# A change to a kernel

A Trainium2 kernel in Tile. Each change is traced through the code before it is run; then its result is given, and at the end why.

## The inputs

From the reference program:

~~~python
D_MODEL = 1024
BATCH = 1
SEQ = 256
DEPTH = 1
CHUNK = 64
GMLP_BLOCK = 128
GMLP_GROUPS = 4
GMLP_WIDTH = D_MODEL
GMLP_GROUP_DIM = GMLP_WIDTH // GMLP_GROUPS
SB_HEADS = 16
SB_HEAD_DIM = 64
SB_WIDTH = SB_HEADS * SB_HEAD_DIM
SB_QBLOCK = 128
D_FF = 2816
N_BRANCHES = 2
D_IN = 2 * GMLP_WIDTH + 3 * SB_WIDTH + N_BRANCHES * D_MODEL
EPS = 1e-6
DEPTH_2 = 2
N_MIXERS = 4
HEAD_DIM = 128
GLA_HEADS = 4
GLA_DK = D_MODEL // 2 // GLA_HEADS
GLA_DV = D_MODEL // GLA_HEADS
GLA_GATE_RANK = 16
GLA_GATE_NORMALIZER = 16.0
GLA_COLS = (GLA_HEADS * GLA_DK, GLA_HEADS * GLA_DK, GLA_HEADS * GLA_DV, GLA_HEADS * GLA_DV, GLA_GATE_RANK)
MOBA_HEADS = D_MODEL // HEAD_DIM
MOBA_BLOCK = 256
MOBA_TOPK = 3
MOBA_QCHUNK = 16
MOBA_COLS = (D_MODEL, D_MODEL, D_MODEL)
ROPE_THETA = 500000.0
ROPE_DIM = HEAD_DIM // 4
NEG_INF = -1e30
GDN_HEADS = D_MODEL // HEAD_DIM
GDN_DK = HEAD_DIM
GDN_WIDTH = GDN_HEADS * GDN_DK
GDN_CONV = 4
HGRN_HEADS = 8
HGRN_F_DIM = 128
def setup_inputs(seed=0):
    out = dict(first_inputs(seed))
    for name, value in second_inputs(seed + 1).items():
        if name != "x":
            out[name + "_2"] = value
    return out
def setup_inputs(seed=0):
    import zlib
    import numpy as np
    out = dict(_drawn_inputs(seed))
    spreads = {}
    factors = {'b_gate': 5.086,
     'gmlp_ln_g': 4.105,
     'gmlp_ln_b': 3.698,
     'ff2_norm': 2.933,
     'gla_b_gk_2': 8.0,
     'gla_norm_g_2': 8.0}
    for name, (base, spread) in spreads.items():
        noise = np.random.default_rng([zlib.crc32(name.encode()), seed]).standard_normal(out[name].shape)
        drawn = base * np.exp(spread * noise) if base else spread * noise
        out[name] = __import__('jax').numpy.asarray(drawn.astype(out[name].dtype))
    for name, factor in factors.items():
        out[name] = (out[name] * factor).astype(out[name].dtype)
    return out
~~~

## The kernel

This version passes the check below. Parts that the changes do not touch are left out, as marked.

~~~python
import math
from contextlib import ExitStack
import numpy as np
import concourse.bacc as bacc
import concourse.bass as bass
import concourse.tile as tile
from concourse import mybir
from concourse._compat import with_exitstack
from concourse.bass_utils import run_bass_kernel_spmd as _run
F32 = mybir.dt.float32
F32R = mybir.dt.float32r
I32 = mybir.dt.int32
AF = mybir.ActivationFunctionType
ALU = mybir.AluOpType
AX = mybir.AxisListType
PSUM = bass.MemoryType.PSUM
P = 128
T = 256
NTB = 2
D = 1024
KT = D // P
DFF = 2816
FC = 256
NFC = DFF // FC
ALPHA = (2.0 * 2) ** 0.25
RAW_BUFS, HI_BUFS = 3, 8
M2_BUFS, M1_BUFS = 10, 6
PSUM_BUFS = {"acc": 4, "wk": 2, "tp": 2}
SLOTS = 10
HELD = 3
WINDOW = 350
def unit_plan():
    plan = []
    def dense(name, cols=1024, c0=0):
        for c in range(c0, c0 + cols // 512):
            plan.append((name, c, 0))
            plan.append((name, c, 1))
    def ffn(tag):
        gu = lambda c: plan.extend([(tag + "gu", c, 0), (tag + "gu", c, 1)])
        gu(0)
        gu(1)
        d = 0
        for c in range(2, NFC):
            if NFC - d > HELD:
                plan.append((tag + "dn", d, 0))
                d += 1
            gu(c)
        while d < NFC:
            plan.append((tag + "dn", d, 0))
            d += 1
    ffn("f1")
    dense("win", 1024, 8)
    dense("win", 1024, 2)
    dense("win", 1024, 0)
    for c in range(2):
        dense("win", 512, 4 + c)
        dense("win", 512, 6 + c)
    dense("wba")
    dense("win", 1024, 10)
    dense("gbb", 2048)
    dense("wout")
    ffn("f2")
    dense("gin", 1024, 2)
    dense("gin", 512, 0)
    dense("gin", 512, 1)
    dense("gin", 1024, 4)
    dense("gout")
    ffn("f3")
    dense("min", 512, 0)
    dense("min", 512, 2)
    dense("min", 512, 1)
    dense("min", 512, 3)
    dense("min", 1024, 4)
    dense("mout")
    ffn("f4")
    return plan
class Rec:
    ENG = {"tensor": "PE", "scalar": "ACT", "vector": "DVE", "gpsimd": "POOL", "sync": "SP"}
    SETS = {AF.Exp: "natural_log_exp_and_others", AF.Ln: "natural_log_exp_and_others", AF.Gelu: "gelu_and_others",
            AF.Silu: "silu_and_others", AF.Sin: "silu_and_others", AF.Sigmoid: "sigmoid_and_others"}
    LAT = {("ACT", "DVE"): 142, ("DVE", "PE"): 205, ("PE", "ACT"): 197, ("DVE", "POOL"): 155, ("DVE", "ACT"): 128,
           ("DVE", "DVE"): 127, ("ACT", "ACT"): 145, ("PE", "DVE"): 196, ("ACT", "POOL"): 180, ("POOL", "PE"): 213,
           ("ACT", "PE"): 230, ("POOL", "DVE"): 60, ("POOL", "POOL"): 60, ("POOL", "ACT"): 130, ("PE", "PE"): 0}
    def __init__(self, nc):
        self.nc = nc
        self.shadow = bacc.Bacc("TRN2", target_bir_lowering=False, num_devices=1)
        self.ops = []
        self.tiles = {}
        self.acc = {}
        self.masks = {}
        self.cur = None
        for e in self.ENG:
            setattr(self, e, _Proxy(self, e))
    def tile(self, pool, shape, dt, tag, name, bufs):
        t = self.shadow.dram_tensor(f"v{len(self.tiles)}_{name}", tuple(shape), dt, kind="ExternalInput").ap()
        self.tiles[t.tensor.name] = {"tag": tag, "bufs": bufs, "psum": tag in PSUM_BUFS, "users": set(), "first": None,
                                     "make": lambda k: pool.tile(shape, dt, tag=f"{tag}{k}", name=name, bufs=1), "real": None}
        return t
    def real(self, v):
        if not isinstance(v, bass.AP) or v.tensor.name not in self.tiles:
            return v
        tl = self.tiles[v.tensor.name]
        if tl["real"] is None:
            t_ = tl["make"](tl["slot"])
            tl["real"] = {t_.dtype: t_.tensor}
            tl["tile"] = t_
        if v.dtype not in tl["real"]:
            tl["real"][v.dtype] = tl["tile"].bitcast(v.dtype).tensor
        return bass.AP(tensor=tl["real"][v.dtype], offset=v.offset, ap=[list(d) for d in v.ap])
    def group(self):
        return _Group(self)
    def region(self, ap):
        key = (ap.offset, tuple(ap.ap))
        if key not in self.masks:
# ... lines 115 to 203 left out
    def schedule(self):
# ... lines 205 to 226 left out
        def at(i):
            o = ops[i]
            return max([0.0] + [end[d] + lat(ops[d]["eng"], o["eng"]) for d in o["deps"]])
# ... lines 230 to 235 left out
        while len(order) < n:
# ... lines 237 to 285 left out
            for tn in tl_of[i]:
                left[tn] -= 1
                if left[tn] == 0:
                    tag = self.tiles[tn]["tag"]
                    free[tag].append((max(end[u] for u in self.tiles[tn]["users"]) + 200.0,
                                      self.tiles[tn]["slot"]))
            for k in succ[i]:
                need[k] -= 1
                if need[k] == 0:
                    ready[ops[k]["eng"]][k] = at(k)
            order.append(i)
            done[i] = True
        self.predicted = max(end)
        return order
    def emit(self, tc):
# ... lines 301 to 303 left out
        for i in self.schedule():
            o = self.ops[i]
            if o["set"] is not None and o["set"] != table:
                table = o["set"]
                self.nc.scalar.preload_act_table_set(table)
            first = None
            for e, method, args, kw in o["emit"]:
                ins = getattr(getattr(self.nc, e), method)(*[self.real(v) for v in args],
                                                           **{k: self.real(v) for k, v in kw.items()})
                first = first or ins
            for tn in o["allocs"]:
                key = (self.tiles[tn]["tag"], self.tiles[tn]["slot"])
                if key in holder:
                    tc.add_manual_dep(first.ins, holder[key].ins.name, info, reason="the order of a slot's tiles")
                holder[key] = first
class _Proxy:
    def __init__(self, rec, eng):
        self._rec, self._eng = rec, eng
    def __getattr__(self, method):
        return lambda *args, **kw: self._rec.call(self._eng, method, args, kw)
class _Group:
    def __init__(self, rec):
        self.rec = rec
    def __enter__(self):
        self.rec.cur = {"eng": None}
    def __exit__(self, *a_):
        self.rec.cur = None
@with_exitstack
def two_blocks(ctx: ExitStack, tc: tile.TileContext, a, out):
    nc = Rec(tc.nc)
    cp = ctx.enter_context(tc.tile_pool(name="consts", bufs=1))
    wp = ctx.enter_context(tc.tile_pool(name="weights", bufs=1))
    big = ctx.enter_context(tc.tile_pool(name="slots", bufs=SLOTS))
    wk = ctx.enter_context(tc.tile_pool(name="work", bufs=2))
    ps = ctx.enter_context(tc.tile_pool(name="psum", bufs=1, space=PSUM))
    plan = unit_plan()
    pos = [0]
    def unit(name, c, h):
        i = pos[0]
        assert plan[i] == (name, c, h), (plan[i], name, c, h)
        pos[0] += 1
        raw = nc.tile(wp, [P, 4, 512], F32, "raw", f"raw{i}", RAW_BUFS)
        nc.sync.dma_start(raw.rearrange("p a b -> p (a b)"), a["w"][i])
        hi, lo = [], []
        for j in range(2):
            h_ = nc.tile(wp, [P, 2, 512], F32R, "hi", f"hi{i}_{j}", HI_BUFS)
            l_ = nc.tile(wp, [P, 2, 512], F32R, "lo", f"lo{i}_{j}", HI_BUFS)
            split_copy(h_, l_, raw[:, 2 * j:2 * j + 2])
            hi += [h_[:, 0], h_[:, 1]]
            lo += [l_[:, 0], l_[:, 1]]
        return hi, lo
    def chunk(name, c):
        u0 = unit(name, c, 0)
        u1 = unit(name, c, 1)
        return [(u[0][k], u[1][k]) for u in (u0, u1) for k in range(4)]
    def mm3(o, l, r, start, stop):
        with nc.group():
            nc.tensor.matmul(o, l[0], r[0], start=start, stop=False)
            nc.tensor.matmul(o, l[0], r[1], start=False, stop=False)
            nc.tensor.matmul(o, l[1], r[0], start=False, stop=stop)
    n_ = [0]
    def nm(s):
        n_[0] += 1
        return f"{s}_{n_[0]}"
    def slot(shape, dt=F32):
        t_ = nc.tile(big, shape, dt, "slot", nm("slot"), SLOTS)
        return t_
    def bank(tag="wk"):
        t_ = nc.tile(ps, [P, 512], F32, tag, nm(tag), PSUM_BUFS[tag])
        return t_
    def m2(shape, dt=F32):
        t_ = nc.tile(wk, shape, dt, "m2", nm("m2"), M2_BUFS)
        return t_
    def m1(shape):
        t_ = nc.tile(wk, shape, F32, "m1", nm("m1"), M1_BUFS)
        return t_
    def small(n):
        t_ = nc.tile(wk, [P, n], F32, "small", nm("small"), 16)
        return t_
    def halves(x, n):
        return x.rearrange("p (a b) -> p a b", b=n)
    consts = nc.tile(cp, [P, 641], F32, "consts", "consts", 1)
    xr = slot([P, NTB, D])
    nc.sync.dma_start(xr[:, 0], a["x"][0:P])
    gvec = {}
    def vec(name, row=0):
        t_ = nc.tile(cp, [P, D], F32, "vec", nm("vec"), 2)
        src = a[name][row:row + 1, :]
        nc.sync.dma_start(t_, bass.AP(tensor=src.tensor, offset=src.offset, ap=[[0, P], [1, D]]))
        return t_
    ff1g = vec("vecs", 0)
    nc.sync.dma_start(consts, a["consts"])
    nc.sync.dma_start(xr[:, 1], a["x"][P:2 * P])
    ident = consts[:, 0:128]
    nupper = consts[:, 128:256]
    nones = consts[:, 256:384]
    reset = consts[:, 384:640]
    mhalf = consts[:, 640:641]
    def split_copy(hi, lo, src):
        nc.scalar.activation(hi, src, AF.Copy)
        nc.vector.tensor_tensor(lo, src, hi.bitcast(F32), op=ALU.subtract)
    def rstd(src, mul, eps):
        n = src.shape[-1]
        m = small(n)
        nc.vector.tensor_scalar(m, src, mul, eps, op0=ALU.mult, op1=ALU.add)
        r = small(n)
        nc.gpsimd.tensor_tensor(r, m, mhalf.to_broadcast([P, n]), op=ALU.pow)
        return r
    def pair():
        return slot([P, KT, T], F32R), slot([P, KT, T], F32R)
    def transpose_into(hl, src, tb, k0=0, n=8):
        for g in range(0, n, 4):
            m = min(4, n - g)
            pt = bank("tp")
            pv = halves(pt, P)
            for j in range(m):
                nc.tensor.transpose(pv[:, j], src[:, (g + j) * P:(g + j + 1) * P], ident)
            d = slice(k0 + g, k0 + g + m)
            t = slice(tb * P, tb * P + P)
            split_copy(hl[0][:, d, t], hl[1][:, d, t], pv[:, :m])
    def rms_scale(src, g, dst):
        sq = slot([P, D])
        ss = small(1)
        nc.scalar.activation(sq, src, AF.Square, accum_out=ss)
        r = rstd(ss, 1.0 / D, 1e-6)
        nc.vector.scalar_tensor_tensor(dst, src, r, g, op0=ALU.mult, op1=ALU.mult)
    def rms_T(hl, tb, g):
        xn = slot([P, D])
        rms_scale(xr[:, tb], g, xn)
        transpose_into(hl, xn, tb)
    def resid(tb, accs, s):
        for h in range(2):
            v = xr[:, tb, h * 512:(h + 1) * 512]
            nc.vector.scalar_tensor_tensor(v, accs[h], s, v, op0=ALU.mult, op1=ALU.add)
    def layernorm(tb, accs, g, b, dst):
        st = small(12)
        for h in range(2):
            v = xr[:, tb, h * 512:(h + 1) * 512]
            nc.vector.scalar_tensor_tensor(v, v, ALPHA, accs[h], op0=ALU.mult, op1=ALU.add)
            nc.vector.bn_stats(st[:, h * 6:h * 6 + 6], v)
        mv = small(2)
        nc.vector.bn_aggr(mv, st)
        r = rstd(mv[:, 1:2], 1.0, 1e-5)
        for h in range(2):
            s = slice(h * 512, (h + 1) * 512)
            nc.vector.scalar_tensor_tensor(xr[:, tb, s], xr[:, tb, s], mv[:, 0:1], g[:, s],
                                           op0=ALU.subtract, op1=ALU.mult)
            nc.vector.scalar_tensor_tensor(dst[:, s], xr[:, tb, s], r, b[:, s], op0=ALU.mult, op1=ALU.add)
    def xs(hl, kt, tb):
        return hl[0][:, kt, tb * P:(tb + 1) * P], hl[1][:, kt, tb * P:(tb + 1) * P]
    def form_a(hl, w, tb, o):
        for k in range(KT):
            mm3(o, xs(hl, k, tb), w[k], k == 0, k == KT - 1)
    def form_b(hl, w, n, o):
        for k in range(KT):
            c = slice(n * P, n * P + P)
            mm3(o, (w[k][0][:, c], w[k][1][:, c]), (hl[0][:, k], hl[1][:, k]), k == 0, k == KT - 1)
    def proj_out(hl, name, epilogue):
        c0 = chunk(name, 0)
        c1 = chunk(name, 1)
        acc = {}
        for tb in range(NTB):
            for h, c in enumerate((c0, c1)):
                acc[tb, h] = bank("acc")
                form_a(hl, c, tb, acc[tb, h])
            epilogue(tb, [acc[tb, 0], acc[tb, 1]])
    def ffn(tag, hl, epilogue, hook=None):
        ht = {}
        def new_ht(c):
            ht[c] = (m2([P, 2, T], F32R), m2([P, 2, T], F32R))
        def act(o, hh):
            sg = m1([P, FC])
            nc.scalar.activation(sg, o[:, 0:FC], AF.Silu)
            nc.vector.tensor_tensor(hh, sg, o[:, FC:2 * FC], op=ALU.mult)
        def hid():
            t_ = m1([P, FC])
            return t_
        acc = {(tb, h): None for tb in range(NTB) for h in range(2)}
        def down(c, u, tb):
            for k in range(2):
                l = (ht[c][0][:, k, tb * P:(tb + 1) * P], ht[c][1][:, k, tb * P:(tb + 1) * P])
                for h in range(2):
                    if acc[tb, h] is None:
                        acc[tb, h] = bank("acc")
                    mm3(acc[tb, h], l, (u[0][2 * k + h], u[1][2 * k + h]), c == 0 and k == 0,
                        c == NFC - 1 and k == 1)
        ws = [chunk(tag + "gu", 0), chunk(tag + "gu", 1)]
        new_ht(0)
        new_ht(1)
        for tb in range(NTB):
            for c in range(2):
                o = bank()
                form_a(hl, ws[c], tb, o)
                hh = hid()
                act(o, hh)
                transpose_into(ht[c], hh, tb, 0, 2)
        d = 0
        for c in range(2, NFC):
            if hook and c == 6:
                hook()
            if NFC - d > HELD:
                u = unit(tag + "dn", d, 0)
                for tb in range(NTB):
                    down(d, u, tb)
                d += 1
            w = chunk(tag + "gu", c)
            new_ht(c)
            for n in range(2):
                o = bank()
                form_b(hl, w, n, o[:, 0:FC])
                form_b(hl, w, 2 + n, o[:, FC:2 * FC])
                hh = hid()
                act(o, hh)
                split_copy(ht[c][0][:, n], ht[c][1][:, n], hh)
        us = [unit(tag + "dn", c, 0) for c in range(d, NFC)]
        for tb in range(NTB):
            for c, u in zip(range(d, NFC), us):
                down(c, u, tb)
            epilogue(tb, [acc[tb, 0], acc[tb, 1]])
    cc = nc.tile(cp, [P, NTB, 32], F32, "cc", "cc", 1)
    sn = nc.tile(cp, [P, NTB, 32], F32, "sn", "sn", 1)
    def rope_tables():
        MAGIC = 1.5 * 2.0 ** 23
        pi_ = nc.tile(cp, [P, NTB], I32, "posi", "posi", 1)
        nc.sync.dma_start(pi_, a["positions"])
        pf = nc.tile(cp, [P, NTB], F32, "posf", "posf", 1)
        nc.vector.tensor_copy(pf, pi_)
        fr = nc.tile(cp, [P, 16], F32, "freq", "freq", 1)
        nc.sync.dma_start(fr, a["freq"])
        def tl():
            t_ = nc.tile(wk, [P, NTB, 16], F32, "rope", nm("rope"), 6)
            return t_
        def to_int(dst, src, mul):
            nc.vector.tensor_scalar(dst, src, mul, MAGIC, op0=ALU.mult, op1=ALU.add)
            nc.vector.tensor_scalar(dst, dst, MAGIC, None, op0=ALU.subtract)
        def frac(dst, src):
            m = tl()
            nc.vector.tensor_scalar(m, src, MAGIC, None, op0=ALU.add)
            nc.vector.tensor_scalar(m, m, MAGIC, None, op0=ALU.subtract)
            nc.vector.tensor_tensor(dst, src, m, op=ALU.subtract)
        rem = tl()
        for tb in range(NTB):
            nc.vector.tensor_scalar(rem[:, tb], fr, pf[:, tb:tb + 1], None, op0=ALU.mult)
        turns = tl()
        from fractions import Fraction
        two_pi = Fraction(int(6283185307179586476925286766559005768394338798750211641949889), 10 ** 60)
        first = True
        for g in (21, 11, 1):
            n = tl()
            to_int(n, rem, 2.0 ** -g)
            nc.vector.scalar_tensor_tensor(rem, n, -(2.0 ** g), rem, op0=ALU.mult, op1=ALU.add)
            left = (Fraction(2 ** g) / two_pi) % 1
            for bits in (12, 24, 48):
# ... lines 557 to 560 left out
                if bits == 12:
                    frac(pr, pr)
                if first:
                    nc.vector.tensor_copy(turns, pr)
                    first = False
                else:
                    nc.vector.tensor_tensor(turns, turns, pr, op=ALU.add)
        nc.vector.scalar_tensor_tensor(turns, rem, 1.0 / (2.0 * math.pi), turns, op0=ALU.mult, op1=ALU.add)
        ang = tl()
        frac(ang, turns)
        nc.vector.tensor_scalar(ang, ang, -0.4999999, 0.4999999, op0=ALU.max, op1=ALU.min)
        nc.scalar.activation(sn[:, :, 16:32], ang, AF.Sin, scale=2.0 * math.pi)
        nc.vector.tensor_scalar(sn[:, :, 0:16], sn[:, :, 16:32], -1.0, None, op0=ALU.mult)
        cs = tl()
        nc.vector.tensor_scalar(cs, turns, 0.25, None, op0=ALU.add)
        frac(cs, cs)
        nc.vector.tensor_scalar(cs, cs, -0.4999999, 0.4999999, op0=ALU.max, op1=ALU.min)
        nc.scalar.activation(cc[:, :, 0:16], cs, AF.Sin, scale=2.0 * math.pi)
        nc.vector.tensor_copy(cc[:, :, 16:32], cc[:, :, 0:16])
    hl = pair()
    for tb in range(NTB):
        rms_T(hl, tb, ff1g)
    def epi_rms(hl_, g, s):
        def f(tb, accs):
            resid(tb, accs, s)
            rms_T(hl_, tb, g)
        return f
    mixg = vec("vecs", 1)
    hl2 = pair()
    ffn("f1", hl, epi_rms(hl2, mixg, 0.5), rope_tables)
    hl = hl2
    def mixer():
        lng = vec("vecs", 4)
        lnb = vec("vecs", 5)
        wm = m2([P, 4, P])
        nc.sync.dma_start(wm, a["wmT"])
        nc.gpsimd.memset(wm[64:128, :, 0:64], 0.0)
        bs = m2([P, 4, P])
        nc.sync.dma_start(bs, bass.AP(tensor=a["bs"].tensor, offset=a["bs"].offset, ap=[[0, P], [P, 4], [1, P]]))
        bg = nc.tile(cp, [P, 16], F32, "bg", "bg", 1)
        nc.sync.dma_start(bg, a["bgate"])
        vs = slot([P, NTB, D])
        ws = [chunk("win", 8), chunk("win", 9)]
        for tb in range(NTB):
            for c in range(2):
                o = bank()
                form_a(hl, ws[c], tb, o)
                nc.scalar.activation(vs[:, tb, c * 512:(c + 1) * 512], o, AF.Copy)
        vl = slot([P, NTB, D])
        for c in range(2):
            w = chunk("win", 2 + c)
            for tb in range(NTB):
                o = bank()
                form_a(hl, w, tb, o)
                d = vl[:, tb, c * 512:(c + 1) * 512]
                nc.scalar.activation(d, o, AF.Gelu)
# ... lines 617 to 622 left out
                for g in range(2):
                    dg = d[:, g * 256:(g + 1) * 256]
                    s = slice(c * 512 + g * 256, c * 512 + (g + 1) * 256)
                    nc.vector.scalar_tensor_tensor(dg, dg, mv[:, 2 * g:2 * g + 1], lng[:, s],
                                                   op0=ALU.subtract, op1=ALU.mult)
                    nc.vector.scalar_tensor_tensor(dg, dg, r[:, g:g + 1], lnb[:, s], op0=ALU.mult, op1=ALU.add)
        sm = slot([P, KT, T])
        for g in range(4):
            o = bank("acc")
            ov = o.rearrange("p (j n t) -> p j n t", j=2, n=2)
            for j in range(2):
                for n in range(2):
                    nc.tensor.matmul(ov[:, j, n], vl[:, n, (2 * g + j) * P:(2 * g + j + 1) * P], wm[:, g],
                                     start=True, stop=True)
            nc.vector.tensor_tensor(sm[:, 2 * g:2 * g + 2].rearrange("p j (n t) -> p (j n) t", n=2),
                                    halves(o, P), bs[:, g:g + 1, :].to_broadcast([P, 4, P]), op=ALU.add)
        ya = pair()
        for c in range(2):
            w = chunk("win", c)
            for n in range(0, 4, 2):
                o = bank()
                for j in range(2):
                    form_b(hl, w, n + j, o[:, j * T:(j + 1) * T])
                for j in range(2):
                    u = m1([P, FC])
                    nc.scalar.activation(u, o[:, j * T:(j + 1) * T], AF.Gelu)
                    k = c * 4 + n + j
                    y = m1([P, FC])
                    nc.vector.tensor_tensor(y, u, sm[:, k], op=ALU.mult)
                    split_copy(ya[0][:, k], ya[1][:, k], y)
        yb = pair()
        qT = slot([P, KT, T])
        kT = slot([P, KT, T])
        def heads(p):
            ws_ = []
            for b in range(2):
                r = slice(64 * b, 64 * b + 64)
                z = bank("acc")
                with nc.group():
                    nc.tensor.matmul(z[:, 0:256], kT[r, p, 0:128], qT[r, p, :], start=True, stop=True)
                    nc.tensor.matmul(z[:, 256:384], kT[r, p, 128:256], qT[r, p, 128:256], start=False, stop=True,
                                     skip_group_check=True)
                e = m2([P, 384])
                nc.scalar.activation(e, z[:, 0:384], AF.Abs)
                nc.scalar.activation(e, e, AF.Exp, scale=-1.0)
                nc.scalar.activation(e, e, AF.Ln, bias=1.0)
                sp = m2([P, 384])
                nc.vector.scalar_tensor_tensor(sp, z[:, 0:384], 0.0, e, op0=ALU.max, op1=ALU.add)
                spd = bass_diag(sp)
                nc.gpsimd.affine_select(spd, spd, pattern=[[0, 2], [1, P]], compare_op=ALU.is_gt, fill=0.0,
                                        base=0, channel_multiplier=-1)
                with nc.group():
                    nc.tensor.matmul(z[:, 0:256], nupper, sp[:, 0:256], start=False, stop=False,
                                     skip_group_check=True)
                    nc.tensor.matmul(z[:, 128:256], nones, sp[:, 256:384], start=False, stop=True,
                                     skip_group_check=True)
                    nc.tensor.matmul(z[:, 256:384], nupper, sp[:, 256:384], start=False, stop=True,
                                     skip_group_check=True)
                w = m2([P, 384])
                nc.scalar.activation(w, z[:, 0:384], AF.Exp)
                wd = bass_diag(w)
                nc.gpsimd.affine_select(wd, wd, pattern=[[0, 2], [1, P]], compare_op=ALU.is_gt, fill=0.0,
                                        base=0, channel_multiplier=-1)
                ws_.append(w)
            ob = bank("acc")
            with nc.group():
                for j, cols, sc in ((0, slice(0, 256), slice(0, 256)), (1, slice(128, 256), slice(256, 384))):
                    for b in range(2):
                        v = slice((2 * p + b) * 64, (2 * p + b) * 64 + 64)
                        nc.tensor.matmul(ob[64 * b:64 * b + 64, cols], vs[:, j, v], ws_[b][:, sc], start=j == 0,
                                         stop=j == 1, skip_group_check=True)
            split_copy(yb[0][:, p], yb[1][:, p], ob[:, 0:256])
        def qk(c, between):
            for dst, base, s in ((qT, 4, 0.125), (kT, 6, 1.0)):
                w = chunk("win", base + c)
                for n in range(0, 4, 2):
                    o = bank()
                    for j in range(2):
                        form_b(hl, w, n + j, o[:, j * T:(j + 1) * T])
                    k = c * 4 + n
                    nc.scalar.activation(dst[:, k:k + 2].rearrange("p a b -> p (a b)"), o, AF.Copy, scale=s)
                    if between:
                        between.pop(0)()
        def heads_of(c):
            return [lambda p=p: heads(p) for p in range(4 * c, 4 * c + 4)]
        qk(0, [])
        qk(1, heads_of(0))
        ma = slot([P, KT, T])
        todo = heads_of(1)
        for c in range(2):
            w = chunk("wba", c)
            for n in range(0, 4, 2):
                o = bank()
                for j in range(2):
                    form_b(ya, w, n + j, o[:, j * T:(j + 1) * T])
                k = c * 4 + n
                nc.scalar.activation(ma[:, k:k + 2].rearrange("p a b -> p (a b)"), o, AF.Copy)
                todo.pop(0)()
        for c in range(2):
            w = chunk("win", 10 + c)
            for n in range(4):
                k = c * 4 + n
                o = bank()
                form_b(hl, w, n, o[:, 0:T])
                g = m1([P, T])
                nc.scalar.activation(g, o[:, 0:T], AF.Sigmoid, bias=bg[:, k:k + 1])
                nc.vector.tensor_tensor(ma[:, k], ma[:, k], g, op=ALU.mult)
        mg = pair()
        for c in range(4):
            w = chunk("gbb", c)
            for n in range(2):
                k = 2 * c + n
                o = bank()
                form_b(hl, w, n, o[:, 0:T])
                form_b(yb, w, 2 + n, o[:, T:2 * T])
                g = m1([P, T])
                nc.scalar.activation(g, o[:, 0:T], AF.Sigmoid, bias=bg[:, 8 + k:9 + k])
                m = m1([P, T])
                nc.vector.tensor_tensor(m, g, o[:, T:2 * T], op=ALU.mult)
                nc.vector.tensor_tensor(m, m, ma[:, k], op=ALU.add)
                split_copy(mg[0][:, k], mg[1][:, k], m)
        return mg
    def bass_diag(t_):
        return t_[:, 0:384].rearrange("p (a b) -> p a b", b=P)[:, 0:3:2]
    mg = mixer()
    ff2g = vec("vecs", 2)
    hl = pair()
# ... lines 750 to 752 left out
    def epi_final(tb, accs):
        resid(tb, accs, 0.5)
        rms_scale(xr[:, tb], fing, xr[:, tb])
        transpose_into(hl2, xr[:, tb], tb)
    ffn("f2", hl, epi_final)
    hl = hl2
    def epi_ln(hl_, g, b):
        def f(tb, accs):
            layernorm(tb, accs, g, b, xr[:, tb])
            transpose_into(hl_, xr[:, tb], tb)
        return f
    def gla():
        H = 4
        gkw = nc.tile(cp, [P, KT, 16], F32, "gkw", "gkw", 1)
        nc.sync.dma_start(gkw, a["gkin"])
        gkhl = slot([P, 2, KT, P], F32R)
        gkh, gkl = gkhl[:, 0], gkhl[:, 1]
        nc.gpsimd.memset(gkh.bitcast(F32), 0.0)
        nc.gpsimd.memset(gkl.bitcast(F32), 0.0)
        split_copy(gkh[:, :, 0:16], gkl[:, :, 0:16], gkw)
        wgk = m2([16, 512])
        nc.sync.dma_start(wgk, a["wgk"])
        bgk = nc.tile(cp, [P, H], F32, "bgk", "bgk", 1)
        nc.sync.dma_start(bgk, a["bgk"])
        ng = m1([P, 256])
        nc.sync.dma_start(ng, bass.AP(tensor=a["gng"].tensor, offset=a["gng"].offset, ap=[[0, P], [1, 256]]))
        v = slot([P, NTB, D])
        ws = [chunk("gin", 2), chunk("gin", 3)]
        for tb in range(NTB):
            for c in range(2):
                o = bank()
                form_a(hl, ws[c], tb, o)
                nc.scalar.activation(v[:, tb, c * 512:(c + 1) * 512], o, AF.Copy)
        gkT = m1([16, T])
        o = bank()
        for k in range(KT):
            mm3(o[:, 0:T], (gkh[:, k], gkl[:, k]), (hl[0][:, k], hl[1][:, k]), k == 0, k == KT - 1)
        nc.scalar.activation(gkT, o[0:16, 0:T], AF.Copy)
        def two():
            t_ = slot([P, 2, H, T])
            return t_[:, 0], t_[:, 1]
        A, la = two()
        for h in range(0, H, 2):
            o = bank()
            for j in range(2):
                oj = o[:, j * T:(j + 1) * T]
                nc.tensor.matmul(oj, wgk[:, (h + j) * P:(h + j + 1) * P], gkT, start=True, stop=True)
                nc.scalar.activation(A[:, h + j], oj, AF.Abs, bias=bgk[:, h + j:h + j + 1])
                nc.vector.tensor_scalar(la[:, h + j], oj, bgk[:, h + j:h + j + 1], 0.0, op0=ALU.add, op1=ALU.min)
        nc.scalar.activation(A, A, AF.Exp, scale=-1.0)
        nc.scalar.activation(A, A, AF.Ln, bias=1.0)
        nc.vector.tensor_tensor(la, la, A, op=ALU.subtract)
        cum, dif = two()
        for h in range(H):
            nc.vector.tensor_tensor_scan(cum[:, h], reset, la[:, h], 0.0, op0=ALU.mult, op1=ALU.add)
        c4 = cum.rearrange("p h (c t) -> p (h c) t", t=64)
        d4 = dif.rearrange("p h (c t) -> p (h c) t", t=64)
        last = c4[:, :, 63:64]
        nc.vector.tensor_tensor(d4, c4, last.to_broadcast([P, 16, 64]), op=ALU.subtract)
        dec = nc.tile(wk, [P, H, 4, 1], F32, "dec", "dec", 1)
        nc.scalar.activation(dec.rearrange("p h c o -> p (h c) o"), last, AF.Exp, scale=1.0 / 16)
        qk = slot([P, 2, H, T])
        for c in range(2):
            w = chunk("gin", c)
            for n in range(0, 4, 2):
                o = bank()
                for j in range(2):
                    form_b(hl, w, n + j, o[:, j * T:(j + 1) * T])
                nc.scalar.activation(qk[:, c, n:n + 2].rearrange("p a b -> p (a b)"), o, AF.Copy)
        q, k = qk[:, 0], qk[:, 1]
        ec, ei = two()
        nc.scalar.activation(ec, cum, AF.Exp, scale=1.0 / 16)
        nc.scalar.activation(ei, cum, AF.Exp, scale=-1.0 / 16)
        f1 = A
        f2 = dif
        nc.scalar.activation(f2, dif, AF.Exp, scale=-1.0 / 16)
# ... lines 829 to 838 left out
        nc.vector.tensor_tensor(k1, k, f1, op=ALU.mult)
# ... lines 840 to 868 left out
        ws = [chunk("gin", 4), chunk("gin", 5)]
        for tb in range(NTB):
# ... lines 871 to 905 left out
    hl = pair()
# ... lines 907 to 910 left out
    hl = hl2
    def moba():
        scale = 128.0 ** -0.5
        qT = slot([P, 8, T])
        kT = slot([P, 8, T])
# ... lines 916 to 918 left out
        def qk(c):
            ws = [chunk("min", c), chunk("min", 2 + c)]
            for tb in range(NTB):
                for w, dst in zip(ws, (qT, kT)):
                    o = bank()
                    form_a(hl, w, tb, o)
                    ov = halves(o, P)
                    t_ = m2([P, 4, P])
                    nc.scalar.activation(t_[:, :, 32:128], ov[:, :, 32:128], AF.Copy)
                    r = m1([P, 4, 32])
                    nc.vector.tensor_tensor(t_[:, :, 0:32], ov[:, :, 0:32],
                                            cc[:, tb:tb + 1, :].to_broadcast([P, 4, 32]), op=ALU.mult)
                    nc.vector.tensor_tensor(r[:, :, 0:16], ov[:, :, 16:32],
                                            sn[:, tb:tb + 1, 0:16].to_broadcast([P, 4, 16]), op=ALU.mult)
                    nc.vector.tensor_tensor(r[:, :, 16:32], ov[:, :, 0:16],
                                            sn[:, tb:tb + 1, 16:32].to_broadcast([P, 4, 16]), op=ALU.mult)
                    nc.vector.tensor_tensor(t_[:, :, 0:32], t_[:, :, 0:32], r, op=ALU.add)
                    pt = bank("tp")
                    pv = halves(pt, P)
                    for j in range(4):
                        nc.tensor.transpose(pv[:, j], t_[:, j], ident)
                    nc.scalar.activation(dst[:, 4 * c:4 * c + 4, tb * P:(tb + 1) * P], pv, AF.Copy)
# ... lines 941 to 994 left out
    hl = pair()
    proj_out(oT, "mout", epi_ln(hl, lng, lnb))
    lng, lnb = vec("vecs", 12), vec("vecs", 13)
    def epi_last(tb, accs):
        y = slot([P, D])
        layernorm(tb, accs, lng, lnb, y)
        nc.sync.dma_start(out[tb * P:(tb + 1) * P], y)
    ffn("f4", hl, epi_last)
    assert pos[0] == len(plan)
    with tc.manual_schedule():
        nc.emit(tc)
def _dense_units(w, cols):
    w = w[:, cols].reshape(2, 4, P, 512)
    return w.transpose(0, 2, 1, 3)
def _units(i):
    c_ = lambda b, n=512: np.arange(b, b + n)
    gu1 = lambda c: np.concatenate([c_(c * FC, FC), c_(DFF + c * FC, FC)])
    cat = lambda a_, b_: np.concatenate([a_, b_], axis=1)
    mats = {
        "f1gu": cat(i["ff1_w_gate"][0], i["ff1_w_up"][0]),
        "f2gu": cat(i["ff2_w_gate"][0], i["ff2_w_up"][0]),
        "f3gu": i["ffn_w_gu_2"][0],
        "f4gu": i["ffn_w_gu_2"][1],
        "f1dn": i["ff1_w_down"][0],
        "f2dn": i["ff2_w_down"][0],
        "f3dn": i["ffn_w_down_2"][0],
        "f4dn": i["ffn_w_down_2"][1],
        "win": i["w_in"][0],
        "wba": i["w_branch_a"][0],
        "gbb": cat(i["w_in"][0][:, 6144:7168], i["w_branch_b"][0]),
        "wout": i["w_out"][0],
        "gin": i["gla_w_in_2"][0],
        "gout": i["gla_w_out_2"][0],
        "min": i["moba_w_in_2"][0],
        "mout": i["moba_w_out_2"][0],
    }
    plan = unit_plan()
    w = np.empty((len(plan), P, 2048), np.float32)
    for n, (name, c, h) in enumerate(plan):
        m = mats[name]
        if name.endswith("dn"):
            u = m[c * 256:(c + 1) * 256].reshape(2, P, 2, 512).transpose(1, 0, 2, 3)
        else:
            if name.endswith("gu"):
                cols = gu1(c)
            elif name == "gbb":
                cols = np.concatenate([c_(c * 256, 256), c_(1024 + c * 256, 256)])
            else:
                cols = c_(c * 512)
            u = _dense_units(m, cols)[h]
        w[n] = u.reshape(P, 2048)
    return w
def _consts():
    c = np.zeros((P, 641), np.float32)
    c[:, 0:128] = np.eye(P, dtype=np.float32)
    c[:, 128:256] = -np.tril(np.ones((P, P), np.float32))
    c[:, 256:384] = -1.0
    c[:, 384:640] = 1.0
    c[:, 384:640:64] = 0.0
    c[:, 640] = -0.5
    return c
def kernel(**inputs):
    i = {k: np.asarray(v) for k, v in inputs.items()}
    col = lambda v, n: np.ascontiguousarray(v.reshape(n, P).T)
    vecs = np.stack([i["ff1_norm"][0], i["mix_norm"][0], i["ff2_norm"][0], i["final_norm"],
                     i["gmlp_ln_g"][0].reshape(D), i["gmlp_ln_b"][0].reshape(D)]
                    + [i[n][l, j] for l in range(2) for j in range(2) for n in ("ln_g_2", "ln_b_2")])
    gin = i["gla_w_in_2"][0]
    arrays = {
        "w": _units(i),
        "x": np.ascontiguousarray(i["x"][0]),
        "vecs": vecs,
        "consts": _consts(),
        "positions": np.ascontiguousarray(i["positions_2"][0].reshape(NTB, P).T),
        "freq": np.tile((500000.0 ** (-np.arange(0, 32, 2) / 32)).astype(np.float32), (P, 1)),
        "wmT": np.ascontiguousarray(i["gmlp_w_s"][0].transpose(2, 0, 1)),
        "bs": np.ascontiguousarray(i["gmlp_b_s"][0]),
        "bgate": col(i["b_gate"][0], 16),
        "gkin": np.ascontiguousarray(gin[:, 3072:3088].reshape(KT, P, 16).transpose(1, 0, 2)),
        "wgk": np.ascontiguousarray(i["gla_w_gk_2"][0]),
        "bgk": col(i["gla_b_gk_2"][0], 4),
        "gng": np.ascontiguousarray(i["gla_norm_g_2"]),
    }
    nc = bacc.Bacc("TRN2", target_bir_lowering=False, num_devices=1)
    a = {n: nc.dram_tensor("in_" + n, v.shape, mybir.dt.from_np(v.dtype), kind="ExternalInput").ap()
         for n, v in arrays.items()}
    out = nc.dram_tensor("out", (T, D), F32, kind="ExternalOutput").ap()
    with tile.TileContext(nc) as tc:
        two_blocks(tc, a, out)
    r = _run(nc, [{"in_" + n: v for n, v in arrays.items()}], core_ids=[0])
    return r.results[0]["out"].reshape(1, T, D)
~~~

## The check

Each version is built for the chip and then run in the instruction-level simulator with its race detector on. The run must end, and the outputs must be finite and agree with the reference within bounds. A version can fail by a data race, a semaphore race, a deadlock, NaN or inf, wrong values, a read of memory that it has not written, or a refusal by the build. The simulator fills memory that was never written with NaN and refuses most reads of bytes that still belong to an earlier tile. Tile gives a tile its slot at its first write; tiles of one tag take their slots in the order in which the code first writes them, while other ready work may be reordered; a deadlock over slots is found when the kernel is built. The race detector takes semaphore waits and drains, with what follows from them, as order. Queue order serves between TensorE's matmuls and transposes, except in the row-tile case below; on another engine it does not order a compute instruction's write after an earlier compute instruction's read, whatever the distance. It also counts as data races, when nothing orders them, two engines on one PSUM bank and 32-partition quadrant, reads included; two matmuls from different row tiles of one tiling mode into one bank and quadrant; and two Pool instructions in which different Q7 cores both read or both write the same 16 partitions, the cores being counted from each operand's start partition. A wait on an engine's compute instruction covers its earlier compute instructions. Most reads of SBUF or PSUM bytes last written under another tensor's name are refused, padding included.

## Change 1, to the kernel above

~~~diff
--- before.py
+++ after.py
@@ -24,7 +24,7 @@
 NFC = DFF // FC
 ALPHA = (2.0 * 2) ** 0.25
 RAW_BUFS, HI_BUFS = 3, 8
-M2_BUFS, M1_BUFS = 10, 6
+M2_BUFS, M1_BUFS = 10, 7
 PSUM_BUFS = {"acc": 4, "wk": 2, "tp": 2}
 SLOTS = 10
 HELD = 3
@@ -338,7 +338,10 @@
     ps = ctx.enter_context(tc.tile_pool(name="psum", bufs=1, space=PSUM))
     plan = unit_plan()
     pos = [0]
+    early = {}
     def unit(name, c, h):
+        if (name, c, h) in early:
+            return early.pop((name, c, h))
         i = pos[0]
         assert plan[i] == (name, c, h), (plan[i], name, c, h)
         pos[0] += 1
@@ -374,15 +377,19 @@
     def m2(shape, dt=F32):
         t_ = nc.tile(wk, shape, dt, "m2", nm("m2"), M2_BUFS)
         return t_
-    def m1(shape):
-        t_ = nc.tile(wk, shape, F32, "m1", nm("m1"), M1_BUFS)
+    def m1(shape, dt=F32):
+        t_ = nc.tile(wk, shape, dt, "m1", nm("m1"), M1_BUFS)
         return t_
     def small(n):
         t_ = nc.tile(wk, [P, n], F32, "small", nm("small"), 16)
         return t_
+    def flat(x):
+        return x.rearrange("p a b -> p (a b)") if len(x.shape) == 3 else x
     def halves(x, n):
         return x.rearrange("p (a b) -> p a b", b=n)
-    consts = nc.tile(cp, [P, 641], F32, "consts", "consts", 1)
+    ident = nc.tile(cp, [P, P], F32, "ident", "ident", 1)
+    mhalf = nc.tile(cp, [P, 1], F32, "mhalf", "mhalf", 1)
+    nc.gpsimd.memset(mhalf, -0.5)
     xr = slot([P, NTB, D])
     nc.sync.dma_start(xr[:, 0], a["x"][0:P])
     gvec = {}
@@ -392,13 +399,7 @@
         nc.sync.dma_start(t_, bass.AP(tensor=src.tensor, offset=src.offset, ap=[[0, P], [1, D]]))
         return t_
     ff1g = vec("vecs", 0)
-    nc.sync.dma_start(consts, a["consts"])
-    nc.sync.dma_start(xr[:, 1], a["x"][P:2 * P])
-    ident = consts[:, 0:128]
-    nupper = consts[:, 128:256]
-    nones = consts[:, 256:384]
-    reset = consts[:, 384:640]
-    mhalf = consts[:, 640:641]
+    nc.sync.dma_start(ident, a["ident"])
     def split_copy(hi, lo, src):
         nc.scalar.activation(hi, src, AF.Copy)
         nc.vector.tensor_tensor(lo, src, hi.bitcast(F32), op=ALU.subtract)
@@ -426,7 +427,9 @@
         ss = small(1)
         nc.scalar.activation(sq, src, AF.Square, accum_out=ss)
         r = rstd(ss, 1.0 / D, 1e-6)
-        nc.vector.scalar_tensor_tensor(dst, src, r, g, op0=ALU.mult, op1=ALU.mult)
+        for h in range(2):
+            s = slice(h * 512, (h + 1) * 512)
+            nc.vector.scalar_tensor_tensor(dst[:, s], src[:, s], r, g[:, s], op0=ALU.mult, op1=ALU.mult)
     def rms_T(hl, tb, g):
         xn = slot([P, D])
         rms_scale(xr[:, tb], g, xn)
@@ -490,13 +493,13 @@
         ws = [chunk(tag + "gu", 0), chunk(tag + "gu", 1)]
         new_ht(0)
         new_ht(1)
-        for tb in range(NTB):
-            for c in range(2):
-                o = bank()
-                form_a(hl, ws[c], tb, o)
-                hh = hid()
-                act(o, hh)
-                transpose_into(ht[c], hh, tb, 0, 2)
+        first = [(tb, c) for tb in range(NTB) for c in range(2)]
+        for tb, c in (sorted(first, key=lambda v: v[1]) if tag == "f1" else first):
+            o = bank()
+            form_a(hl, ws[c], tb, o)
+            hh = hid()
+            act(o, hh)
+            transpose_into(ht[c], hh, tb, 0, 2)
         d = 0
         for c in range(2, NFC):
             if hook and c == 6:
@@ -578,6 +581,8 @@
         nc.scalar.activation(cc[:, :, 0:16], cs, AF.Sin, scale=2.0 * math.pi)
         nc.vector.tensor_copy(cc[:, :, 16:32], cc[:, :, 0:16])
     hl = pair()
+    early["f1gu", 0, 0] = unit("f1gu", 0, 0)
+    nc.sync.dma_start(xr[:, 1], a["x"][P:2 * P])
     for tb in range(NTB):
         rms_T(hl, tb, ff1g)
     def epi_rms(hl_, g, s):
@@ -599,6 +604,11 @@
         nc.sync.dma_start(bs, bass.AP(tensor=a["bs"].tensor, offset=a["bs"].offset, ap=[[0, P], [P, 4], [1, P]]))
         bg = nc.tile(cp, [P, 16], F32, "bg", "bg", 1)
         nc.sync.dma_start(bg, a["bgate"])
+        tri = m2([P, 2 * P])
+        nc.sync.dma_start(tri, a["tri"])
+        trir = nc.tile(cp, [P, 2 * P], F32R, "trir", "trir", 1)
+        nc.scalar.activation(trir, tri, AF.Copy)
+        nupper, nones = trir[:, 0:P], trir[:, P:2 * P]
         vs = slot([P, NTB, D])
         ws = [chunk("win", 8), chunk("win", 9)]
         for tb in range(NTB):
@@ -654,42 +664,50 @@
         qT = slot([P, KT, T])
         kT = slot([P, KT, T])
         def heads(p):
-            ws_ = []
-            for b in range(2):
-                r = slice(64 * b, 64 * b + 64)
-                z = bank("acc")
-                with nc.group():
-                    nc.tensor.matmul(z[:, 0:256], kT[r, p, 0:128], qT[r, p, :], start=True, stop=True)
-                    nc.tensor.matmul(z[:, 256:384], kT[r, p, 128:256], qT[r, p, 128:256], start=False, stop=True,
+            za, zb = bank("acc"), bank("acc")
+            zs = (halves(za, T), halves(zb[:, 0:256], P))
+            with nc.group():
+                for b in range(2):
+                    r = slice(64 * b, 64 * b + 64)
+                    nc.tensor.matmul(zs[0][:, b], kT[r, p, 0:128], qT[r, p, :], start=b == 0, stop=True,
                                      skip_group_check=True)
-                e = m2([P, 384])
-                nc.scalar.activation(e, z[:, 0:384], AF.Abs)
+                for b in range(2):
+                    r = slice(64 * b, 64 * b + 64)
+                    nc.tensor.matmul(zs[1][:, b], kT[r, p, 128:256], qT[r, p, 128:256], start=b == 0, stop=True,
+                                     skip_group_check=True)
+            hi, lo, w = [], [], []
+            def strict(t_):
+                nc.gpsimd.affine_select(t_, t_, pattern=[[0, 2], [1, P]], compare_op=ALU.is_gt, fill=0.0, base=0,
+                                        channel_multiplier=-1)
+            for z, new in zip(zs, (m2, m1)):
+                n = z.shape[-1]
+                e = new([P, 2, n])
+                nc.scalar.activation(e, z, AF.Abs)
                 nc.scalar.activation(e, e, AF.Exp, scale=-1.0)
                 nc.scalar.activation(e, e, AF.Ln, bias=1.0)
-                sp = m2([P, 384])
-                nc.vector.scalar_tensor_tensor(sp, z[:, 0:384], 0.0, e, op0=ALU.max, op1=ALU.add)
-                spd = bass_diag(sp)
-                nc.gpsimd.affine_select(spd, spd, pattern=[[0, 2], [1, P]], compare_op=ALU.is_gt, fill=0.0,
-                                        base=0, channel_multiplier=-1)
-                with nc.group():
-                    nc.tensor.matmul(z[:, 0:256], nupper, sp[:, 0:256], start=False, stop=False,
-                                     skip_group_check=True)
-                    nc.tensor.matmul(z[:, 128:256], nones, sp[:, 256:384], start=False, stop=True,
-                                     skip_group_check=True)
-                    nc.tensor.matmul(z[:, 256:384], nupper, sp[:, 256:384], start=False, stop=True,
-                                     skip_group_check=True)
-                w = m2([P, 384])
-                nc.scalar.activation(w, z[:, 0:384], AF.Exp)
-                wd = bass_diag(w)
-                nc.gpsimd.affine_select(wd, wd, pattern=[[0, 2], [1, P]], compare_op=ALU.is_gt, fill=0.0,
-                                        base=0, channel_multiplier=-1)
-                ws_.append(w)
+                nc.vector.scalar_tensor_tensor(flat(e), flat(z), 0.0, flat(e), op0=ALU.max, op1=ALU.add)
+                strict(e[:, :, 0:P])
+                hi.append(new([P, 2, n], F32R))
+                lo.append(new([P, 2, n], F32R))
+                split_copy(hi[-1], lo[-1], e)
+            with nc.group():
+                for s in (hi[0], lo[0]):
+                    nc.tensor.matmul(zs[0], nupper, s, start=False, stop=False, skip_group_check=True)
+            with nc.group():
+                for s in (hi[1], lo[1]):
+                    nc.tensor.matmul(zs[0][:, :, P:T], nones, s, start=False, stop=True, skip_group_check=True)
+                for s in (hi[1], lo[1]):
+                    nc.tensor.matmul(zs[1], nupper, s, start=False, stop=True, skip_group_check=True)
+            for z, new in zip(zs, (m2, m1)):
+                w.append(new([P, 2, z.shape[-1]]))
+                nc.scalar.activation(w[-1], z, AF.Exp)
+                strict(w[-1][:, :, 0:P])
             ob = bank("acc")
             with nc.group():
-                for j, cols, sc in ((0, slice(0, 256), slice(0, 256)), (1, slice(128, 256), slice(256, 384))):
+                for j, cols in ((0, slice(0, 256)), (1, slice(128, 256))):
                     for b in range(2):
                         v = slice((2 * p + b) * 64, (2 * p + b) * 64 + 64)
-                        nc.tensor.matmul(ob[64 * b:64 * b + 64, cols], vs[:, j, v], ws_[b][:, sc], start=j == 0,
+                        nc.tensor.matmul(ob[64 * b:64 * b + 64, cols], vs[:, j, v], w[j][:, b], start=j == 0,
                                          stop=j == 1, skip_group_check=True)
             split_copy(yb[0][:, p], yb[1][:, p], ob[:, 0:256])
         def qk(c, between):
@@ -763,6 +781,9 @@
         return f
     def gla():
         H = 4
+        reset = m1([P, T])
+        nc.gpsimd.memset(reset, 1.0)
+        nc.gpsimd.memset(reset[:, 0:T:64], 0.0)
         gkw = nc.tile(cp, [P, KT, 16], F32, "gkw", "gkw", 1)
         nc.sync.dma_start(gkw, a["gkin"])
         gkhl = slot([P, 2, KT, P], F32R)
@@ -1044,15 +1065,8 @@
             u = _dense_units(m, cols)[h]
         w[n] = u.reshape(P, 2048)
     return w
-def _consts():
-    c = np.zeros((P, 641), np.float32)
-    c[:, 0:128] = np.eye(P, dtype=np.float32)
-    c[:, 128:256] = -np.tril(np.ones((P, P), np.float32))
-    c[:, 256:384] = -1.0
-    c[:, 384:640] = 1.0
-    c[:, 384:640:64] = 0.0
-    c[:, 640] = -0.5
-    return c
+def _tri():
+    return np.concatenate([-np.tril(np.ones((P, P), np.float32)), -np.ones((P, P), np.float32)], axis=1)
 def kernel(**inputs):
     i = {k: np.asarray(v) for k, v in inputs.items()}
     col = lambda v, n: np.ascontiguousarray(v.reshape(n, P).T)
@@ -1064,7 +1078,8 @@
         "w": _units(i),
         "x": np.ascontiguousarray(i["x"][0]),
         "vecs": vecs,
-        "consts": _consts(),
+        "ident": np.eye(P, dtype=np.float32),
+        "tri": _tri(),
         "positions": np.ascontiguousarray(i["positions_2"][0].reshape(NTB, P).T),
         "freq": np.tile((500000.0 ** (-np.arange(0, 32, 2) / 32)).astype(np.float32), (P, 1)),
         "wmT": np.ascontiguousarray(i["gmlp_w_s"][0].transpose(2, 0, 1)),
~~~

### Trace

1. The hunks in order.
- `M1_BUFS` goes from 6 to 7.
- `unit` gains the `early` cache.
- `m1` takes a dtype; `flat` is new; `consts` is replaced by the tiles `ident` and `mhalf` (GpSimd memset).
- The `consts` load goes, `ident` gets its own DMA, and the load of `xr[:, 1]` moves.
- `rms_scale` writes `dst` in two halves of 512.
- `ffn` reorders its first four blocks for "f1".
- Unit ("f1gu", 0, 0) is fetched early, then `xr[:, 1]` is loaded.
- `mixer` loads `tri` (tag m2) and copies it to `trir` (F32R), which gives `nupper` and `nones`.
- `heads` is rewritten: two "acc" banks `za` and `zb`, both heads in each, with hi/lo tiles in m2 and m1.
- `gla` builds `reset` in m1 with two memsets.
- The host passes "ident" and "tri".

2. Does the early fetch break the plan count? `early["f1gu", 0, 0] = unit("f1gu", 0, 0)` runs with `pos` 0 and an empty cache. `plan[0]` is ("f1gu", 0, 0), and `pos` becomes 1. The later `chunk(tag + "gu", 0)` pops that entry, then asks for ("f1gu", 0, 1), which is `plan[1]`. The counts agree. The early unit holds 2 "hi" and 2 "lo" slots of 8, and `rms_T` asks for none of them.

3. Who writes the moved names before the first read? `xr[:, 1]` is loaded just above `for tb in range(NTB): rms_T(hl, tb, ff1g)`, whose trip tb=1 is its first reader. `ident` is loaded before the first `transpose_into`. `mhalf` is set at its definition, and `rstd` reads it later. The memset of `mhalf` and the pow both start at partition 0, so each Q7 core reads its own partitions. `_tri` gives `-np.tril` in columns 0:128 and -1 in 128:256, matching the slices `trir[:, 0:P]` and `trir[:, P:2 * P]`; both values are exact in F32R.

4. Is the split `rms_scale` safe in place? In `epi_final`, `dst` and `src` are both `xr[:, tb]`. Trip h=0 reads and writes columns 0:512, and trip h=1 columns 512:1024. Both depend on `r`, computed from the whole row beforehand. The halves are disjoint, so neither reads the other's output.

5. The "f1" order becomes (0,0), (1,0), (0,1), (1,1). Each block writes `ht[c]` at token columns `tb * P`, k 0:2. All four are written before the first `down`. Only the order moves.

6. Score matmuls in `heads`, shapes first. `halves(za, T)` is [128, 2, 256]: b=0 is columns 0:256 of `za` and b=1 is columns 256:512, one 2 KiB bank. `halves(zb[:, 0:256], P)` is [128, 2, 128]: b=0 is columns 0:128 and b=1 is columns 128:256 of `zb`.
For p=0 the group issues four matmuls:
- b=0: operands `kT[0:64, 0, 0:128]` and `qT[0:64, 0, :]`, output `za` columns 0:256, partitions 0 to 127.
- b=1: operands `kT[64:128, 0, 0:128]` and `qT[64:128, 0, :]`, output `za` columns 256:512, partitions 0 to 127.
- b=0 and b=1 again, into `zb` columns 0:128 and 128:256.
Trips p=3 and p=7 differ only in the index p.

7. Are these different row tiles? The Trainium skill, "TensorE: Matmul & The Clock Gate", states that the row position of a tile comes from the partition at which the operands start, and that matmuls in distinct row groups run concurrently. The line `r = slice(64 * b, 64 * b + 64)` gives starts 0 and 64, each with 64 contraction rows. So b=0 and b=1 are two row tiles of the same 64-row mode.

8. Do they share a bank and quadrant? Both outputs have M=128, since `kT[r, p, 0:128]` has 128 columns, so each covers all four quadrants. Both lie in `za`. Disjoint columns give no protection: the Trainium skill, "PSUM — Partial Sum Buffer", states that two TensorE writes from different row tiles into one bank and quadrant collide, and that software must synchronise them. In the old code `z = bank("acc")` stood inside `for b in range(2)`, so each row tile had its own PSUM tile. The change removes that separation.

9. Does anything order the pair? They are adjacent TensorE instructions inside one `with nc.group():`, and `emit` issues a group's instructions back to back in `for e, method, args, kw in o["emit"]`. Tile gives two TensorE instructions queue order only, and the check does not accept queue order across row tiles. The one printed manual edge, `tc.add_manual_dep(first.ins, holder[key].ins.name, ...)`, attaches to the first instruction of an operation and points to the slot's previous holder. The b=1 matmul might wait for producers of `kT` and `qT`, which are ScalarE copies that do not follow from the b=0 matmul. Parts of `call` and `emit` are left out. On the printed lines, the two writes into `za` are unordered: a race at `heads(0)`, repeated in `zb` and at every p.

10. Written-bits, had the pair been ordered. `start=b == 0` clears the bits of the whole bank at b=0; b=1 finds its columns clear and overwrites. The later `start=False` matmuls then add onto columns already written: `zs[0]` 512 columns, `zs[0][:, :, P:T]` columns 128:256 and 384:512, `zs[1]` columns 0:256. Their moving sizes are 512, 256 and 256, within one bank. These use all 128 rows. The sums match the old three products, now as hi plus lo.

11. The mask. `strict(e[:, :, 0:P])` covers [128, 2, 128], matching `pattern=[[0, 2], [1, P]]`. For `zs[0]` these are queries 0:128 against keys 0:128; for `zs[1]` the whole tile is queries 128:256 against keys 128:256. Those are the two diagonal blocks per head. All operands are SBUF, legal for GpSimd. The `scalar_tensor_tensor` has one PSUM input, `flat(z)`, and `e` in place.

12. The `ob` matmuls contract over 128 partitions of `vs` and `w[j]`, and write partitions 0:64 and 64:128, which are column tiles in different quadrants. Each j=0 start clears only its own quadrants, then j=1 adds on columns 128:256.

13. Slots and space. One `heads` call takes 3 "acc" banks of 4, 4 m2 tiles of 10 and 4 m1 tiles of 7. The m2 slot grows for [128, 2, 256] fp32 no further than the 2048 bytes that `ht` already needs. The new m1 tiles are 1024 bytes. In bytes per partition: the extra m1 slot adds at most 2048 (`m1([P, 256])` is 1024; lines left out may hold larger), `trir` 1024, `ident` 512, `mhalf` 4, against 2564 freed by `consts`. The growth is small. `reset` holds one m1 slot until the scans, beside `ng` and `gkT`, three of seven; `reset[:, 0:T:64]` zeroes columns 0, 64, 128 and 192 as before.

14. Weighing. The early fetch, the moved loads, the written-bits and the masks close. A build refusal over the 3-D F32R matmul operands or space remains possible but is not shown by any printed line. The race of step 9 holds on every schedule, since the two matmuls are issued together, and is met at the first `heads` call. The forecast is a PSUM bank conflict between row tiles 0 and 64 in `za`, reported as a data race.

Verdict before the run: it fails with a data race (chance of passing: 4 in 100).

### Result

The version failed with a data race.

~~~text
PsumBankConflict: PSUM bank conflict (core 0): PE WRITE(acc_224_3029) and the earlier PE WRITE(acc_224_3029) both use PSUM bank 4, partitions 0-31, and nothing orders them: the earlier instruction is PE instruction #1905 and engine PE is only synchronized with PE instructions through #1808. PSUM collision: two Tensor Engine matmuls from different row tiles (stationary operands at SBUF partitions 0 and 64, tiling mode 64x128) write the same PSUM bank quadrant (partitions 0-127 and 0-127) without ordering. The PE array runs different row tiles of one tiling mode concurrently; on trn2 this is NRT error 1004 (PSUM_COLLISION) at 4 or more fp32 columns per matmul and silently wrong sums at 1-2 columns.
Prior Instruction I-3030 :  PE Matmult out=[dt.float32@acc_224_3029_set:[[512, 128], [1, 256]]] in=[dt.float32@slot_217_2789_set:[[2048, 64], [1, 256]], dt.float32@slot_218_2912_set:[[2048, 64], [1, 128]]] start_tensor_calc=True stop_tensor_calc=True tile_size=(64, 128) tile_position=(0, 0) 
Current Instruction I-3031 :  PE Matmult out=[dt.float32@acc_224_3029_set+256:[[512, 128], [1, 256]]] in=[dt.float32@slot_217_2789_set+131072:[[2048, 64], [1, 256]], dt.float32@slot_218_2912_set+131072:[[2048, 64], [1, 128]]] start_tensor_calc=False stop_tensor_calc=True tile_size=(64, 128) tile_position=(64, 0)  update:S[PE_49]+=2
~~~

## Trying a fix

Step 9 of the trace already found this fault: `acc_224_3029` is `za`, and I-3030 and I-3031 are its b=0 and b=1 score matmuls, from SBUF partitions 0 and 64, mode 64x128, columns 0:256 and 256:512. Each head needs its own bank; `zb` has the same fault.

~~~diff
--- before.py
+++ after.py
@@ -666,47 +666,38 @@
         def heads(p):
             za, zb = bank("acc"), bank("acc")
-            zs = (halves(za, T), halves(zb[:, 0:256], P))
             with nc.group():
-                for b in range(2):
+                for b, z in enumerate((za, zb)):
                     r = slice(64 * b, 64 * b + 64)
-                    nc.tensor.matmul(zs[0][:, b], kT[r, p, 0:128], qT[r, p, :], start=b == 0, stop=True,
+                    nc.tensor.matmul(z[:, 0:256], kT[r, p, 0:128], qT[r, p, :], start=True, stop=True)
+                    nc.tensor.matmul(z[:, 256:384], kT[r, p, 128:256], qT[r, p, 128:256], start=False, stop=True,
                                      skip_group_check=True)
-                for b in range(2):
-                    r = slice(64 * b, 64 * b + 64)
-                    nc.tensor.matmul(zs[1][:, b], kT[r, p, 128:256], qT[r, p, 128:256], start=b == 0, stop=True,
-                                     skip_group_check=True)
-            hi, lo, w = [], [], []
+            w = []
             def strict(t_):
                 nc.gpsimd.affine_select(t_, t_, pattern=[[0, 2], [1, P]], compare_op=ALU.is_gt, fill=0.0, base=0,
                                         channel_multiplier=-1)
-            for z, new in zip(zs, (m2, m1)):
-                n = z.shape[-1]
-                e = new([P, 2, n])
-                nc.scalar.activation(e, z, AF.Abs)
+            for z in (za, zb):
+                e = m2([P, 384])
+                nc.scalar.activation(e, z[:, 0:384], AF.Abs)
                 nc.scalar.activation(e, e, AF.Exp, scale=-1.0)
                 nc.scalar.activation(e, e, AF.Ln, bias=1.0)
-                nc.vector.scalar_tensor_tensor(flat(e), flat(z), 0.0, flat(e), op0=ALU.max, op1=ALU.add)
-                strict(e[:, :, 0:P])
-                hi.append(new([P, 2, n], F32R))
-                lo.append(new([P, 2, n], F32R))
-                split_copy(hi[-1], lo[-1], e)
-            with nc.group():
-                for s in (hi[0], lo[0]):
-                    nc.tensor.matmul(zs[0], nupper, s, start=False, stop=False, skip_group_check=True)
-            with nc.group():
-                for s in (hi[1], lo[1]):
-                    nc.tensor.matmul(zs[0][:, :, P:T], nones, s, start=False, stop=True, skip_group_check=True)
-                for s in (hi[1], lo[1]):
-                    nc.tensor.matmul(zs[1], nupper, s, start=False, stop=True, skip_group_check=True)
-            for z, new in zip(zs, (m2, m1)):
-                w.append(new([P, 2, z.shape[-1]]))
-                nc.scalar.activation(w[-1], z, AF.Exp)
-                strict(w[-1][:, :, 0:P])
+                nc.vector.scalar_tensor_tensor(e, z[:, 0:384], 0.0, e, op0=ALU.max, op1=ALU.add)
+                strict(bass_diag(e))
+                hi = m2([P, 384], F32R)
+                lo = m2([P, 384], F32R)
+                split_copy(hi, lo, e)
+                with nc.group():
+                    for s, stop in ((hi, False), (lo, True)):
+                        nc.tensor.matmul(z[:, 0:384], nupper, s, start=False, stop=stop, skip_group_check=True)
+                        nc.tensor.matmul(z[:, 128:256], nones, s[:, 256:384], start=False, stop=stop,
+                                         skip_group_check=True)
+                w.append(m2([P, 384]))
+                nc.scalar.activation(w[-1], z[:, 0:384], AF.Exp)
+                strict(bass_diag(w[-1]))
             ob = bank("acc")
             with nc.group():
-                for j, cols in ((0, slice(0, 256)), (1, slice(128, 256))):
+                for j, cols, sc in ((0, slice(0, 256), slice(0, 256)), (1, slice(128, 256), slice(256, 384))):
                     for b in range(2):
                         v = slice((2 * p + b) * 64, (2 * p + b) * 64 + 64)
-                        nc.tensor.matmul(ob[64 * b:64 * b + 64, cols], vs[:, j, v], w[j][:, b], start=j == 0,
+                        nc.tensor.matmul(ob[64 * b:64 * b + 64, cols], vs[:, j, v], w[b][:, sc], start=j == 0,
                                          stop=j == 1, skip_group_check=True)
             split_copy(yb[0][:, p], yb[1][:, p], ob[:, 0:256])
~~~

Row tile 0 now writes only `za` and row tile 64 only `zb`, so no bank takes both. The hi and lo products remain, now over 384 columns, with the `nones` term on 128:256. One call needs 8 of 10 m2 tiles, each 1536 bytes within the present 2048, and 3 of 4 banks; m1 pressure falls. Risks are slot order and a later fault, in `gla` for instance, which the stopped run never reached. These weigh less than the direct cure. Chance of passing: 85 in 100.

The patched version passed the check.

The run confirms the cure in the simulator; the patched version was not run on a chip. Both score matmuls of a tile now start at one partition. "so no bank takes both" is too strong: four slots rotate, so a bank may serve both row tiles in turn, under successive tiles. "Each head needs its own bank" is stricter than the rule, which also allows one bank with a wait between the writes of the two row tiles. Given up is the packing of two heads into one bank: the `nupper` and `nones` products of a call take eight matmuls instead of six. The printed code shows no other place to mend.

## Why change 1 failed

The rule, from the Trainium skill ("PSUM — Partial Sum Buffer"): TensorE writes from different row tiles of one tiling mode into one bank and quadrant must be synchronised by software, and queue order does not serve. Before the change a separate `z = bank("acc")` for each `b` protected these lines, since two live tiles do not share a bank. On a chip the skill gives error 1004 from 4 fp32 columns per matmul, and these write 256.

The trace in hindsight. Steps 7 to 9 decided it and hold. Step 9 and "holds on every schedule" in step 14 rested partly on left-out lines of `call` and `emit`; the message shows no wait between the two matmuls in this run. In step 13, "at most 2048" was a guess at left-out lines; the largest printed m1 tile is 1024 bytes. The failing version reached the simulator, which settles the doubt of step 14 over space and the building of the 3-D F32R operands. The repeat in `zb` was not reported, as the check stopped earlier. The patched version passed with the early fetch, the moved loads and the new `reset` in place.

To carry over. When a change puts the outputs of several matmuls, such as those of two heads, into one PSUM tile, compare the start partitions of their operands: in one tiling mode different starts are different row tiles, and disjoint columns do not let them share a bank and quadrant without a wait or an explicit drain.
